# Trunk block mixing convolution, pooling and DFT branches with a squared-ReLU feed-forward

A Trainium2 kernel in Tile, and a series of changes to it. Each change is traced through the code, then its result is given.

The kernel keeps 1280 token columns in tagged slots of the pool "big" and multiplies fp32 data as high and low F32R parts, with three matmuls per product in `passes`. Gated convolution, pooling and DFT terms are summed into `M[k]`, split by `merged_split`, and projected into `H` with a running sum of squares. The feed-forward stage forms seven block products per tile (P1 to P7) in two-bank "z" tiles with four slots, spills their squared-ReLU combinations to `t_d`, and reads them back through `load2` and `prepare2` for the second product. A last stage turns sums of squares into `rb2`, gates `H` in `first_gate`, and scales and stores the output. Tile derives the semaphores from the accesses, SP issues in program order, and each tag's `bufs` limits how many of its tiles live at once.

## The inputs

The reference program's inputs, by name, type and shape:

~~~text
x_prompt: float32 [1, 256, 1024]
x_sample: float32 [1, 1024, 1024]
p_prompt: float32 [1, 1, 256, 256]
p_sample: float32 [1, 1, 1024, 256]
norm_mix_g: float32 [1, 1024]
w_in: float32 [1, 1024, 7168]
b_gate: float32 [1, 3072]
pool_w: float32 [1, 4, 256, 256]
pool_scale: float32 [1, 1024]
conv_w: float32 [1, 31, 1024]
conv_b: float32 [1, 1024]
conv_ln_g: float32 [1, 1024]
conv_ln_b: float32 [1, 1024]
conv_out_w: float32 [1, 1024, 1024]
fnet_w: float32 [1, 4, 256, 256]
w_o: float32 [1, 1024, 1024]
norm_ff_g: float32 [1, 1024]
w_ff1: float32 [1, 1024, 4096]
w_ff2: float32 [1, 4096, 1024]
norm_ple_g: float32 [1, 1024]
w_ple_gate: float32 [1, 1024, 1024]
w_ple_proj: float32 [1, 256, 1024]
final_norm_g: float32 [1024]
~~~

## The kernel

This version passes the check below. Parts that the changes do not touch are left out, as marked.

~~~python
from collections import deque
import numpy as np
import concourse.bass as bass
import concourse.tile as tile
from concourse import mybir
F32 = mybir.dt.float32
F32R = mybir.dt.float32r
AF = mybir.ActivationFunctionType
ALU = mybir.AluOpType
P = 128
KT = 8
S = 1024
R = 256
T = S + R
SLOT = 1288
WIDE = 1328
GAP = 15
TAPS = 31
HT = (TAPS + 1) // 2
HV = 664
HC = 648
NH = T // 2
HB = ((0, 0, 320), (512, 320, 320))
NB = ((0, 512), (512, 512), (1024, 256))
EW, OW = 642, 638
EPS = 1e-6
V_GMIX, V_GFF, V_GPLE, V_GFIN, V_BG, V_PS, V_CB, V_LG, V_LB, V_CWT = 0, 8, 16, 24, 32, 56, 64, 72, 80, 88
NV = V_CWT + KT * TAPS
NEDGE = 4 * 40
NCONST = NV + P + 10 + 1 + 4 + NEDGE
class Weights:
    def __init__(self, nc, pool, units):
        self.nc, self.pool, self.units = nc, pool, units
        self.raw, self.split = {}, {}
        self.loaded = self.prepared = self.at = 0
    def load(self, upto, parts=1):
        todo = []
        while self.loaded < min(upto, len(self.units)):
            i = self.loaded
            if self.units[i][1] is not None:
                self.raw[i] = self.pool.tile([P, 1024], F32, tag="wr", bufs=2, name=f"wr{i}")
# ... lines 42 to 50 left out
    def load_into(self, tiles):
        for t in tiles:
            self.nc.sync.dma_start(out=t[:, :1024], in_=self.units[self.loaded][1])
            self.raw[self.loaded] = t[:, :1024]
            self.loaded += 1
    def prepare_parts(self, parts):
        raw = self.raw.pop(self.prepared)
        hi, lo = self.operands()
        for c in range(0, 1024, 1024 // parts):
            cols = slice(c, c + 1024 // parts)
            self.nc.vector.tensor_copy(out=hi[:, cols], in_=raw[:, cols])
            self.nc.vector.tensor_tensor(out=lo[:, cols], in0=raw[:, cols], in1=hi[:, cols].bitcast(F32),
                                         op=ALU.subtract)
            yield
    def operands(self):
        i = self.prepared
        self.prepared += 1
        self.split[i] = tuple(self.pool.tile([P, 1024], F32R, tag=t, bufs=3, name=f"{t}{i}") for t in ("wh", "wl"))
        return self.split[i]
    def prepare(self, upto):
        nc = self.nc
        while self.prepared < min(upto, len(self.units)):
            i = self.prepared
            self.load(i + 1)
            raw = self.raw.pop(i)
            eng = self.units[i][0]
            hi, lo = self.operands()
            if eng in "dq":
                nc.vector.tensor_copy(out=hi, in_=raw)
            else:
                nc.scalar.activation(out=hi, in_=raw, func=AF.Copy)
            (nc.gpsimd if eng in "pq" else nc.vector).tensor_tensor(
                out=lo, in0=raw, in1=hi[:, :].bitcast(F32), op=ALU.subtract)
    def next(self, ahead=2, loads=3):
        i = self.at
        self.at += 1
        self.prepare(i + 1 + ahead)
        self.load(i + loads + ahead)
        return self.split.pop(i)
def trunk_tile(tc, nc, a):
    from contextlib import ExitStack
    with ExitStack() as ctx:
        _trunk(ctx, tc, nc, a)
def _trunk(ctx, tc, nc, a):
    from contextlib import ExitStack
    cp = ctx.enter_context(tc.tile_pool(name="const", bufs=1))
    wp = ctx.enter_context(tc.tile_pool(name="wts", bufs=2))
    bp = ctx.enter_context(tc.tile_pool(name="big", bufs=1))
    dp = ctx.enter_context(tc.tile_pool(name="spill", bufs=1, space=bass.MemoryType.DRAM))
    psum = {}
    def psum_pools(stack, n, **pools):
        psum.clear()
        for name, (banks, bufs) in pools.items():
            pool_ = stack.enter_context(tc.tile_pool(name=f"{name}{n}", bufs=bufs, space=bass.MemoryType.PSUM,
                                                     reuse_waits="tile"))
            psum[name] = pool_, banks
    stage_psum = ExitStack()
    psum_pools(stage_psum, 0, mm=(3, 2), sm=(1, 2))
    ctx.enter_context(tc.manual_schedule(engines={mybir.EngineType.SP}))
    dve, act, pe, pool, sp = nc.vector, nc.scalar, nc.tensor, nc.gpsimd, nc.sync
    BUFS = dict(R=16, F=8, v=2, c=2, q=2, s=3)
    count = [0]
    def slot(tag, dt=F32, name="x"):
        count[0] += 1
        cols = WIDE if tag in "vc" else SLOT
        return bp.tile([P, cols], dt, tag=tag, bufs=BUFS[tag], name=f"{name}{count[0]}")
    def spill(cols, name):
        count[0] += 1
        return dp.tile([P, cols], F32, tag=f"{name}{count[0]}", name=f"d_{name}{count[0]}")
    def psum_tile(tag):
        count[0] += 1
        pool_, banks = psum[tag]
        return pool_.tile([P, 512 * banks], F32, tag=tag, name=f"{tag}{count[0]}")
    def mm_psum():
        return psum_tile("mm")
    def sm_psum():
        return psum_tile("sm")
    def f32(ap):
        return ap.bitcast(F32)
    cst = cp.tile([P, NCONST], F32, name="cst")
    o = NV
    ident = cst[:, o:o + P]
    o += P
    mhalf = cst[:, o:o + 10]
    o += 10
    ones_col = cst[:, o:o + 1]
    o += 1
    last_scale = cst[:, o:o + 4].rearrange("p (i s) -> p i s", i=2)
    o += 4
    edge = cst[:, o:o + NEDGE]
    mean_col = cp.tile([P, 1], F32, name="mean_col")
    dve.memset(mean_col, 1.0 / 1024.0)
    def vec(base, i):
        return cst[:, base + i:base + i + 1]
    bg = deque()
    def pump(budget):
        while bg and budget > 0:
            try:
                budget -= next(bg[0])
            except StopIteration:
                bg.popleft()
    def drain():
        pump(1e9)
    def passes(ps, w, x, wc, xo, blocks, first, last, between=None, resumed=False):
        (wh, wl), (xh, xl) = w, x
        for n, (ww, xx) in enumerate(((wh, xh), (wh, xl), (wl, xh))):
            for po, xb, size in blocks:
                ins = pe.matmul(ps[:, po:po + size], ww[:, wc:wc + P], xx[:, xo + xb:xo + xb + size],
                                start=first and n == 0, stop=last and n == 2, skip_group_check=resumed)
                if between:
                    next(between, None)
        return ins
    TB = tuple((b, b, n) for b, n in NB)
    def mtile(ps, w, xs, wcs, blocks=TB, xo=0, first=True, last=True):
        for j, (x, wc) in enumerate(zip(xs, wcs)):
            passes(ps, w, x, wc, xo, blocks, first and j == 0, last and j == len(xs) - 1)
    def split(src, tag, name, cols=T, lo_tag=None, eng=dve):
        hi = slot(tag, dt=F32R, name=name + "h")
        lo = slot(lo_tag or tag, dt=F32R, name=name + "l")
        act.activation(out=hi[:, :cols], in_=src[:, :cols], func=AF.Copy)
        eng.tensor_tensor(out=lo[:, :cols], in0=src[:, :cols], in1=f32(hi[:, :cols]), op=ALU.subtract)
        return hi, lo
    def half_operand(src, tag, name, eng=dve):
        t = slot(tag, dt=F32R, name=name)
        hi, lo = t[:, :NH], t[:, NH:2 * NH]
        act.activation(out=hi, in_=src, func=AF.Copy)
        eng.tensor_tensor(out=lo, in0=src, in1=f32(hi), op=ALU.subtract)
        return hi, lo
    def by_blocks(x):
        return x.rearrange("p (b c) -> p b c", c=NH // 2)
    def half_of(ps):
        return ps[:, :1024].rearrange("p (b c) -> p b c", c=512)[:, :, :NH // 2]
    def token_rsqrt(ss, lo=0, hi=T):
        n = (hi - lo) // P
        pc = sm_psum()
        for _ in token_sums(pc, ss, lo, hi):
            pass
        return rsqrt_of(pc, n)
    def token_sums(pc, ss, lo=0, hi=T):
        for j in range((hi - lo) // P):
            pe.matmul(pc[:, j:j + 1], ss[:, lo + j * P:lo + (j + 1) * P], ones_col, start=True, stop=True)
            yield
    def rsqrt_of(pc, n):
        count[0] += 1
        c = cp.tile([P, 10], F32, tag="cmp", bufs=2, name=f"cmp{count[0]}")
        r = cp.tile([P, 10], F32, tag="cmr", bufs=2, name=f"cmr{count[0]}")
        dve.tensor_scalar(out=c[:, :n], in0=pc[:, :n], scalar1=1.0 / 1024.0, scalar2=EPS,
                          op0=ALU.mult, op1=ALU.add)
        pool.tensor_tensor(out=r[:, :n], in0=c[:, :n], in1=mhalf[:, :n], op=ALU.pow)
        return r
    def token_rows(r, dst, lo=0, hi=T, by_dma=True):
        n = (hi - lo) // P
        if by_dma:
# ... lines 204 to 206 left out
            rt = cp.tile([10, P], F32, tag="cmt", bufs=1, name=f"cmt{count[0]}")
            act.activation(out=rt[:n, :], in_=ps[:n, :P], func=AF.Copy)
            d = dp.tile([1, T], F32, tag=f"rt{count[0]}", name=f"d_rt{count[0]}")
# ... lines 210 to 212 left out
        for j0 in range(0, n, 4):
# ... lines 214 to 218 left out
            act.activation(out=dst[:, lo + j0 * P:lo + (j0 + m) * P], in_=ps[:, :m * P], func=AF.Copy)
    def token_stat(ss, dst, by_dma=True):
        token_rows(token_rsqrt(ss), dst, by_dma=by_dma)
    def stat_steps(ss, dst, k0, k1):
        r = []
        return {k0: lambda: r.append(token_rsqrt(ss)), k1: lambda: token_rows(r[0], dst)}
# ... lines 225 to 242 left out
    def row_tile(name):
        count[0] += 1
        return cp.tile([P, T], F32, tag="rb", bufs=1, name=f"{name}_{count[0]}")
    wpool = wp
    W = Weights(nc, wpool, units)
    K8 = [k * P for k in range(KT)]
    def pool_raw(b, tag):
        t = slot(tag, name="wpr")
        sp.dma_start(out=t[:, :1024], in_=a["w_pool"][b])
        return t
    PARTS = (slice(0, 512), slice(512, T)), (slice(0, T),)
# ... lines 254 to 264 left out
    F = []
# ... lines 266 to 276 left out
    def square(k):
        if k == 0:
            act.activation(out=ss[:, :T], in_=F[k][:, :T], func=AF.Square)
        else:
# ... lines 281 to 285 left out
            dve.tensor_tensor(out=ss[:, :T], in0=ss[:, :T], in1=sq[:, :T], op=ALU.add)
    def proj(ps, w, i, k, between=None):
        passes(ps, w, ph[k], k * 512 + (i % 4) * P, 0, TB, k == 0, k == 1, between)
    prj = {}
    def proj_out(i, ps):
        st = slot("R" if i < 5 else "s", name="prj")
        act.activation(out=st[:, :T], in_=ps[:, :T], func=AF.Copy)
        prj[i] = st
    def proj_spill(i):
        sp.dma_start(out=proj_d[:, i * T:(i + 1) * T], in_=prj.pop(i)[:, :T])
# ... lines 296 to 308 left out
    def channel_map_out(g, pm_, ps_):
        t = slot("cv"[g % 2], dt=F32R, name="mw")
        for src, h, l, n in ((pm_[:, :512], t[:, :512], t[:, 512:1024], 512),
                             (ps_[:4], mid[0][:4, g * 256:(g + 1) * 256], mid[1][:4, g * 256:(g + 1) * 256], 256)):
            act.activation(out=h, in_=src, func=AF.Copy)
            dve.tensor_tensor(out=l, in0=src, in1=f32(h), op=ALU.subtract)
        mw_t.append(t)
    def xn_scale(k):
        dve.scalar_tensor_tensor(out=F[k][:, :T], in0=F[k][:, :T], scalar=vec(V_GMIX, k), in1=rb,
                                 op0=ALU.mult, op1=ALU.mult)
    def pool_slots():
        return slot("R", dt=F32R, name="wph"), slot("R", dt=F32R, name="wpl")
    def pool_split(raw, hi, lo):
        dve.tensor_copy(out=hi[:, :1024], in_=raw[:, :1024])
        dve.tensor_tensor(out=lo[:, :1024], in0=raw[:, :1024], in1=f32(hi[:, :1024]), op=ALU.subtract)
# ... lines 324 to 353 left out
    def map_step(g, w):
        return g, *channel_map(g, w, sm_psum(), sm_psum()[:, :256])
    xnh = []
    def xn_hi(k):
        hi = slot("R", dt=F32R, name="xnh")
        xnh.append(hi)
        return act.activation(out=hi[:, :T], in_=F[k][:, :T], func=AF.Copy)
    def xn_lo(k, eng=dve):
        lo = slot("R", dt=F32R, name="xnl")
        ins = eng.tensor_tensor(out=lo[:, :T], in0=F[k][:, :T], in1=f32(xnh[k][:, :T]), op=ALU.subtract)
        X.append((xnh[k], lo))
        return ins
    E = mybir.EngineType
# ... lines 367 to 402 left out
        def proj_tile(i):
            ps = mm_psum()
            proj(ps, w, i, 0)
            proj(ps, w, i, 1)
            return ps
# ... lines 408 to 503 left out
    msp_d = dp.tile([16, 1024], F32, tag="msp", name="d_msp")
# ... lines 505 to 526 left out
    def pooled(i, u):
# ... lines 528 to 550 left out
        yield 1.8
    def pair(xs, blocks=TB, between=()):
        between = dict(between)
        ws = [W.next(), W.next(1)]
# ... lines 555 to 574 left out
    def up_evac(i, ps):
        u = slot("v", name="up")
        for c0, c1 in ((0, 8), (1032, 1040), (1296, 1304)):
            pool.memset(u[:, c0:c1], 0.0)
        act.activation(out=u[:, 8:1032], in_=ps[:, :S], func=AF.Copy)
        act.activation(out=u[:, 1040:1296], in_=ps[:, S:T], func=AF.Copy)
        return u
    gate_d = []
    def gate(i):
        ps = single()
        st = slot("s", name="gt")
        act.activation(out=st[:, :T], in_=ps[:, :T], func=AF.Sigmoid, bias=vec(V_BG, i))
        d = spill(T, "gate")
        act.dma_start(out=d, in_=st[:, :T])
        gate_d.append(d)
    Z = []
    def zsplit(k):
        Z.append(split(F[k], "svcqFFFF"[k], "z", lo_tag="svcqFFFs"[k]))
        yield 1.4
# ... lines 594 to 625 left out
    EB = ((0, 0, 322), (512, 322, 320))
    OB = ((0, 0, 320), (512, 320, 318))
    u_d = {}
    def u_evac(key, ps, blocks, cols):
# ... lines 630 to 634 left out
        if key == ("e", "sp"):
            d = dp.tile([16, EW], F32, tag="usp", name="d_usp")
# ... lines 637 to 662 left out
    C = [None] * 8
    lsum = []
    pair_w = cp.tile([P, KT, HT], F32, name="pair_w")
# ... lines 666 to 708 left out
    def swish_splits():
        while free and waiting:
            SW.append(split(C[waiting.popleft()], "R", "sw"))
            yield 1.4
    def layernorm():
        t = lsum[0]
        mu = slot("v", name="mu")
        def mean():
            for b, n in NB:
                ps = sm_psum()
                pe.matmul(ps[:, :n], mean_col.to_broadcast([P, P]), t[:, b:b + n], start=True, stop=True)
                act.activation(out=mu[:, b:b + n], in_=ps[:, :n], func=AF.Copy)
# ... lines 721 to 774 left out
    def reload(d, tag="s", name="rl", cols=T, dt=F32):
        t = slot(tag, dt=dt, name=name)
        (pool if dt == F32R else sp).dma_start(out=t[:, :cols], in_=d)
        return t
    X = SW
    M = [None] * 8
    D = [None] * 4
    def dft_load(i, tag):
        D[i] = slot(tag, dt=F32R, name="dft")
        pool.dma_start(out=D[i], in_=a["dft"][i])
    def contribute(m, gt, product):
        if M[m] is None:
            M[m] = slot("F", name="m")
            product(M[m])
        else:
            product(gt)
            dve.tensor_tensor(out=M[m][:, :T], in0=M[m][:, :T], in1=gt[:, :T], op=ALU.add)
    def conv_out(m, ps, gt):
        contribute(m, gt, lambda d: dve.tensor_tensor(
            out=d[:, :T], in0=ps[:, :T], in1=gt[:, :T], op=ALU.mult))
    def pool_out(m, r, gt):
        contribute(m, gt, lambda d: dve.scalar_tensor_tensor(
            out=d[:, :T], in0=r[:, :T], scalar=vec(V_PS, m), in1=gt[:, :T], op0=ALU.mult, op1=ALU.mult))
    MW, UP = {}, {}
    def m_load(g):
        t = MW[g] = slot("v", dt=F32R, name="mw")
        pool.dma_start(out=t[:, :1024], in_=mw_d[g])
        pool.dma_start(out=t[:16, 1024:1280], in_=msp_d[:, g * 256:(g + 1) * 256])
    def u_load(par, g):
        UP[(par, g)] = reload(u_d[(par, g)], "c", "u" + par, 2 * (EW if par == "e" else OW), F32R)
    def usp_load():
        nonlocal usp
        usp = slot("R", dt=F32R, name="usp")
        pool.dma_start(out=usp[:16, :EW], in_=u_d[("e", "sp")])
    usp = None
    PAIRS = ((("e", 0), ("e", 128)), (("e", 256), ("e", 384)), (("e", 512), ("o", 0)),
# ... lines 811 to 833 left out
    def last_tokens(g, loc, ps):
# ... lines 835 to 845 left out
        last = loc["last"] = cp.tile([P, 8], F32, tag="last", bufs=2, name=f"last{count[0]}")
        if g == 0:
            last_evac(last, ps)
    def last_evac(last, ps):
        for ct in range(2):
            dve.tensor_tensor(
                out=last[:, 4 * ct:4 * ct + 4].rearrange("p (i s) -> p i s", i=2),
                in0=ps[:, 2 * ct:2 * ct + 2, None].to_broadcast([P, 2, 2]), in1=last_scale, op=ALU.mult)
    ungated, gated = deque(), deque()
    def gate_mult(eng):
        m, y, gt = ungated.popleft()
        eng.tensor_tensor(out=y[:, :T], in0=y[:, :T], in1=gt[:, :T], op=ALU.mult)
        gated.append((m, y))
    def gate_add():
        m, y = gated.popleft()
        dve.tensor_tensor(out=M[m][:, :T], in0=M[m][:, :T], in1=y[:, :T], op=ALU.add)
# ... lines 862 to 865 left out
        def tab(i, o0, n):
            return D[i][:, o0:o0 + n], D[i + 1][:, o0:o0 + n]
        def terms(out, *ts):
            for j, (key, (hi, lo)) in enumerate(ts):
                (th, oh), (tl, ol) = loc[g][key]
                for n, (t, off, c) in enumerate(((th, oh, hi), (tl, ol, hi), (th, oh, lo))):
                    pe.matmul(out, t[:, off + ct * P:off + (ct + 1) * P], c,
                              start=j == 0 and n == 0, stop=j == len(ts) - 1 and n == 2)
# ... lines 874 to 908 left out
    def step_load(kind, m):
        if kind == "conv":
            return reload(gate_d[8 + m], "s", "gt")
        return reload(pooled_d[m], "vc"[m % 2], "pl"), reload(gate_d[m], "q", "gt")
    loc = [{} for _ in range(4)]
    ahead = deque(step_load(*s) for s in steps[:2])
    for n, (kind, m) in enumerate(steps):
        if n + 2 < len(steps):
            ahead.append(step_load(*steps[n + 2]))
        now = ahead.popleft()
        if kind == "pool":
            pool_out(m, *now)
            continue
# ... lines 922 to 926 left out
        if m == 7:
            first = channel_dft(0, loc[0])
            inside.update({0: lambda: (usp_load(), dft_load(0, "R")),
                           1: lambda: dft_load(1, "R"),
                           2: lambda: (dft_load(2, "R"), dft_load(3, "R"))})
            inside.update({k: lambda: next(first) for k in range(4, KT)})
        if m == 0:
            pss = pair(X)
# ... lines 935 to 937 left out
    MG = [[None] * KT, [None] * KT]
    def merged_split(k, half, eng=dve):
        MG[half][k] = half_operand(M[k][:, half * NH:half * NH + NH], "R", "mg", eng)
    bs = row_tile("bs")
    with tc.manual_schedule(engines={E.PE, E.DVE, E.Activation, E.Pool}):
        for _ in first:
            pass
        dve.tensor_tensor(out=now[:, :T], in0=ps[:, :T], in1=now[:, :T], op=ALU.mult)
        gated.append((7, now))
        for g in range(3):
            if g < 2:
                m_load(g + 2)
            pos = [position_dft(2 * g + ct, loc) for ct in range(2)]
            chan = channel_dft(g + 1, loc[g + 1])
            for c in "0000C00C1C011C+1C111":
                if c == "+":
                    gate_mult(pool)
                    gate_add()
                else:
                    next(chan if c == "C" else pos[int(c)])
            for _ in chan:
                pass
            if g == 2:
                for k in range(2):
                    for half in range(2):
                        merged_split(k, half, (dve, pool)[k])
            next(pos[1])
            gate_mult(pool)
            if g < 2:
                gate_add()
        pos = [position_dft(6 + ct, loc) for ct in range(2)]
        for _ in range(6):
            next(pos[0])
        merged_split(2, 0)
        merged_split(2, 1)
        gate_add()
        next(pos[0])
        gate_mult(pool)
        for _ in range(6):
            next(pos[1])
        merged_split(3, 0)
        merged_split(3, 1)
        gate_add()
        next(pos[1])
        gate_mult(pool)
        for k in range(4, KT):
            if k > 5:
                gate_add()
            merged_split(k, 0)
        for k in range(4, KT):
            merged_split(k, 1)
    H = [None] * 8
    HALF = (slice(0, NH), slice(NH, T))
    h_d = [spill(T, "h") for _ in range(KT)]
    def half_square(ss, h, half, first):
        cols = HALF[half]
        if first:
            act.activation(out=ss[:, cols], in_=h[:, cols], func=AF.Square)
            return
        sq = slot("q", name="hsq")
        act.activation(out=sq[:, :NH], in_=h[:, cols], func=AF.Square)
        dve.tensor_tensor(out=ss[:, cols], in0=ss[:, cols], in1=sq[:, :NH], op=ALU.add)
    def residual(i, half):
        x = slot("s", name="x")
        sp.dma_start(out=x[:, :NH], in_=a["xT"][i][:, HALF[half]])
        return x
    def h_evac(i, half, ps, x):
        cols = HALF[half]
        if half == 0:
            H[i] = slot("F", name="h")
        dve.tensor_tensor(out=by_blocks(H[i][:, cols]), in0=half_of(ps), in1=by_blocks(x[:, :NH]), op=ALU.add)
        act.dma_start(out=h_d[i][:, cols], in_=H[i][:, cols])
        half_square(ss, H[i], half, i == 0)
    def normed(k, half):
        cols = HALF[half]
        dve.scalar_tensor_tensor(out=H[k][:, cols], in0=H[k][:, cols], scalar=vec(V_GFF, k), in1=rb[:, cols],
                                 op0=ALU.mult, op1=ALU.mult)
    OPS = {n: [None] * 4 for n in ("B11", "B21", "B22", "T1", "T2", "T3", "T4")}
    ss = slot("c", name="hss")
    with tc.manual_schedule(engines={E.PE}):
        for half in range(2):
            pss, ws, xs = [], [], []
            for i in range(8):
                xs.append(residual(i, half))
                if i < 2:
                    ws.append(W.next())
                    pss.append(mm_psum())
                    if i == 0:
                        continue
                    for k in range(10):
                        for n in range(2):
                            j = k - 2 * n
                            if 0 <= j < KT:
                                passes(pss[n], ws[n], MG[half][j], K8[j], 0, HB, j == 0, j == KT - 1)
                    for n in range(2):
                        h_evac(n, half, pss[n], xs[n])
                else:
                    w = W.next()
                    ps = mm_psum()
                    for j in range(KT):
                        passes(ps, w, MG[half][j], K8[j], 0, HB, j == 0, j == KT - 1)
                    h_evac(i, half, ps, xs[i])
                if half and i == 1:
# ... lines 1041 to 1044 left out
                if half and i >= 3:
                    for k in {3: (0, 4), 4: (1, 5), 5: (2, 6), 6: (3, 7)}.get(i, ()):
                        normed(k, 0)
                        OPS["B21" if k > 3 else "B11"][k % 4] = half_operand(H[k][:, HALF[0]], "R", "xn")
        stage_psum.close()
        stage_psum = ExitStack()
        psum_pools(stage_psum, 1, z=(2, 4))
        z_psum = lambda: psum_tile("z")
        t_d = {n: spill(16 * NH, n.lower()) for n in OPS}
        ring = [0]
        def weight_split(src):
            ring[0] += 1
            t = wpool.tile([P, 1024], F32R, tag=("wh", "wl")[ring[0] % 2], bufs=3, name=f"wx{ring[0]}")
            hi, lo = t[:, :512], t[:, 512:]
            act.activation(out=hi, in_=src, func=AF.Copy)
            dve.tensor_tensor(out=lo, in0=src, in1=f32(hi), op=ALU.subtract)
            return hi, lo
        def pair_raw(i):
            if i == 0:
                r = [slot("v", name="wr") for _ in range(2)]
            else:
                count[0] += 1
                r = [wpool.tile([P, 1024], F32, tag="wr", bufs=2, name=f"wr{count[0]}_{n}") for n in range(2)]
            for n in range(2):
                sp.dma_start(out=r[n][:, :1024], in_=a["w_ff1"][i + 16 * n])
            return [r[n // 2][:, (n % 2) * 512:(n % 2 + 1) * 512] for n in range(4)]
        def add(out, x, y, op=ALU.add):
            dve.tensor_tensor(out=out, in0=x, in1=y, op=op)
        def pair_weights(i):
            a11, a12, a21, a22 = pair_raw(i)
            w = {}
            def make(n):
                if n == "P1":
                    w[n] = weight_split(a11)
                elif n == "P2":
                    w[n] = weight_split(a12)
                elif n == "P5":
                    add(a21, a21, a22)
                    w[n] = weight_split(a21)
# ... lines 1084 to 1086 left out
                    w[n] = weight_split(a11)
                elif n == "P7":
                    w[n] = weight_split(a21)
                elif n == "P3":
                    add(a12, a12, a11, ALU.subtract)
                    w[n] = weight_split(a12)
                else:
                    w[n] = weight_split(a22)
                return w[n]
            return make
        SECOND = {"P1": "B11", "P2": "B21", "P3": "B22", "P4": "T4", "P5": "T1", "P6": "T2", "P7": "T3"}
        OPEN = ("P1", "P2", "P5")
        sequence = [(int(s[1]), "P" + s[0]) for s in "10 20 11 21 50 60 51 70 61 30 71 40 31 41".split()]
        sequence += [(i, n) for i in range(2, 16) for n in ("P1", "P5", "P6", "P2", "P7", "P3", "P4")]
        makers, made = {}, deque()
        prepared = 0
        def prepare(upto):
            nonlocal prepared
            while prepared < min(upto, len(sequence)):
                i, n = sequence[prepared]
                if i not in makers:
                    makers[i] = pair_weights(i)
                made.append(makers[i](n))
                prepared += 1
        Z, S_, out_x, out_y = {}, {}, {}, {}
        def square_relu(out, x):
            dve.scalar_tensor_tensor(out=out, in0=x, scalar=0.0, in1=x, op0=ALU.max, op1=ALU.mult)
        def keep(n, i, x):
            sp.dma_start(out=t_d[n][:, i * NH:(i + 1) * NH], in_=x)
        def evacuate(i, n):
            z = Z[i, "P5" if n in ("P5", "P3") else "P2" if n == "P2" else "P1"]
            if n == "P1":
                out_x[i] = slot("s", name="hx")
                act.activation(out=by_blocks(out_x[i][:, :NH]), in_=half_of(z), func=AF.Copy)
            elif n == "P2":
                x = out_x[i][:, :NH]
                add(by_blocks(x), half_of(z), by_blocks(x))
                square_relu(x, x)
                keep("B11", i, x)
            elif n == "P5":
                out_y[i] = slot("q" if i % 2 else "s", name="hy")
                act.activation(out=by_blocks(out_y[i][:, :NH]), in_=half_of(z), func=AF.Copy)
            elif n == "P6":
                act.activation(out=by_blocks(out_x[i][:, NH:T]), in_=half_of(z), func=AF.Copy)
            elif n == "P7":
                y = out_y[i][:, :NH]
                add(by_blocks(y), half_of(z), by_blocks(y))
                square_relu(y, y)
                keep("B22", i, y)
            elif n == "P3":
                x = out_x[i][:, NH:T]
                add(by_blocks(x), half_of(z), by_blocks(x))
                square_relu(x, x)
            else:
                b11, b12, b22, b21 = (t[:, c] for t in (out_x[i], out_y[i]) for c in HALF)
                act.activation(out=by_blocks(b21), in_=half_of(z), func=AF.Relu)
                act.activation(out=b21, in_=b21, func=AF.Square)
                t = slot("F", name="ht")
                t1, t2 = t[:, :NH], t[:, NH:T]
                add(t1, b12, b11, ALU.subtract)
                keep("T1", i, t1)
                add(b12, b22, b12, ALU.subtract)
                keep("T3", i, b12)
                add(t2, b22, t1, ALU.subtract)
                keep("T2", i, t2)
                keep("B21", i, b21)
                add(b11, b21, t2, ALU.subtract)
                keep("T4", i, b11)
        def product(i, n, w, between=()):
            if n in OPEN:
                Z[i, n] = z_psum()
            z = Z[i, "P5" if n in ("P5", "P3") else "P2" if n == "P2" else "P1"]
            for k in range(4):
                passes(z, w, OPS[SECOND[n]][k], k * P, 0, HB, n in OPEN and k == 0, k == 3, resumed=n not in OPEN)
                if k in between:
                    between[k]()
            evacuate(i, n)
        def second_sums():
            nonlocal stat_ps, r
            stat_ps = z_psum()
            for _ in token_sums(stat_ps, ss, NH, T):
                pass
            r = rsqrt_of(stat_ps, 5)
        def second_rows():
            for j in range(5):
                c = 512 + j * P if j < 4 else P
                pe.matmul(stat_ps[:, c:c + P], r[:, j:j + 1].to_broadcast([P, P]), ident, start=True, stop=True)
            act.activation(out=rb[:, NH:NH + 512], in_=stat_ps[:, 512:1024], func=AF.Copy)
            act.activation(out=rb[:, NH + 512:T], in_=stat_ps[:, P:2 * P], func=AF.Copy)
            q = [(H[k][:, :NH], H[k][:, NH:T], H[k + 4][:, :NH], H[k + 4][:, NH:T]) for k in range(4)]
            for k in range(4):
                normed(k, 1)
                b11, b12, b21, b22 = q[k]
                add(b11, b12, b11, ALU.subtract)
                OPS["T1"][k] = half_operand(b11, "R", "xn")
            for k in range(4):
                normed(k + 4, 1)
                b11, b12, b21, b22 = q[k]
                add(b11, b22, b11, ALU.subtract)
                OPS["T2"][k] = half_operand(b11, "R", "xn")
            for k in range(4):
                b11, b12, b21, b22 = q[k]
                add(b12, b22, b12, ALU.subtract)
                OPS["T3"][k] = half_operand(b12, "v" if k < 2 else "c", "xn")
                add(b21, b21, b11, ALU.subtract)
            for k in range(4):
                OPS["B22"][k] = half_operand(q[k][3], "F", "xn")
            for k in range(4):
                OPS["T4"][k] = half_operand(q[k][2], "F" if k else "q", "xn")
        stat_ps = None
        AHEAD = 5
        for at, (i, n) in enumerate(sequence):
            prepare(at + 1 + AHEAD)
            hooks = {0: {3: second_sums}, 1: {2: second_rows}}.get(at, {})
            product(i, n, made.popleft(), hooks)
        SUMS = (("P1", "B11", 0, 0), ("P6", "T2", 0, 1), ("P7", "T3", 1, 1), ("P4", "T4", 1, 0),
                ("P2", "B21", 0, 0), ("P5", "T1", 1, 1), ("P3", "B22", 0, 1))
        S2, S3 = {}, {}
        steps2 = [(p, tp) for p in range(7) for tp in range(8)]
        def block(i, j, tp, t=None):
            if t is None:
                count[0] += 1
                t = wpool.tile([P, 1024], F32, tag="wr", bufs=2, name=f"wr{count[0]}")
            sp.dma_start(out=t, in_=a["w_ff2"][(i * 2 + j) * 8 + tp])
            return t
        raws2, ops2 = deque(), deque()
        def load2(n):
            p, tp = steps2[n]
            name, second = SUMS[p][:2]
            raw = {}
            raw["t"] = slot("s", name="tr")
            sp.dma_start(out=raw["t"][:, :T], in_=t_d[second][:, tp * T:(tp + 1) * T])
            if name == "P1":
                raw["a"] = block(0, 0, tp)
                S3[tp] = block(1, 0, tp, slot("R", name="s3")[:, :1024])
            elif name != "P7":
                raw["a"] = block(*{"P6": (1, 1), "P4": (1, 1), "P2": (0, 1), "P5": (0, 0), "P3": (0, 1)}[name], tp)
            raws2.append(raw)
        def prepare2(n):
            p, tp = steps2[n]
            name = SUMS[p][0]
            raw = raws2.popleft()
            x = [half_operand(raw["t"][:, c], "vc"[n % 2], "tx") for c in HALF]
            w = raw.get("a")
            if name == "P1":
                add(S3[tp], w, S3[tp], ALU.subtract)
            elif name == "P6":
                t = S2[tp] = slot("R", name="s2")[:, :1024]
                add(t, w, S3[tp], ALU.subtract)
                w = t
            elif name == "P7":
                w = S3.pop(tp)
            elif name == "P5":
                add(w, S2[tp], w)
            elif name == "P3":
                add(w, w, S2.pop(tp), ALU.subtract)
            count[0] += 1
            hi, lo = (wpool.tile([P, 1024], F32R, tag=t, bufs=3, name=f"{t}f{count[0]}") for t in ("wh", "wl"))
            act.activation(out=hi, in_=w, func=AF.Copy)
            dve.tensor_tensor(out=lo, in0=w, in1=f32(hi), op=ALU.subtract)
            ops2.append((x, (hi, lo)))
        loaded2 = prepared2 = 0
        ss = row_tile("hss")
        XP = [[None] * KT, [None] * KT]
        def scaled_half(k, half):
            t = slot("R", dt=F32R, name="hp")
            hi, lo = t[:, :NH], t[:, NH:T]
            h, g = H[k][:, HALF[half]], vec(V_GPLE, k)
            act.activation(out=hi, in_=h, func=AF.Copy, scale=g)
            dve.scalar_tensor_tensor(out=lo, in0=h, scalar=g, in1=f32(hi), op0=ALU.mult, op1=ALU.subtract)
            XP[half][k] = hi, lo
        for n, (p, tp) in enumerate(steps2):
            name, _, oh, th = SUMS[p]
            while loaded2 < min(n + 3, len(steps2)):
                load2(loaded2)
                loaded2 += 1
            while prepared2 < min(n + 2, len(steps2)):
                prepare2(prepared2)
                prepared2 += 1
            if p == 0 and 1 < tp < 6:
                for k in (2 * tp - 4, 2 * tp - 3):
                    H[k] = slot("F", name="h")
                    sp.dma_start(out=H[k][:, :T], in_=h_d[k])
            x, w = ops2.popleft()
            if tp == 0 and name in OPEN:
                Z = [z_psum() for _ in range(4)]
            for m in range(4):
                for t in range(2):
                    passes(Z[m], w, x[t], t * 512 + m * P, 0, HB, tp == 0 and t == 0 and name in OPEN,
                           tp == 7 and t == 1, resumed=name not in OPEN)
                if tp == 7:
                    h = by_blocks(H[4 * oh + m][:, HALF[th]])
                    add(h, half_of(Z[m]), h)
                    if name in ("P2", "P5", "P3"):
                        half_square(ss, H[4 * oh + m], th, m == 0 and name != "P3")
            if p == 4 and tp == 7:
                for k in range(4, KT):
                    half_square(ss, H[k], 0, False)
            if p == 5 and tp < 4:
                scaled_half(tp, 0)
                scaled_half(4 + tp, 0)
            if p == 6 and tp < 4:
                scaled_half(4 + tp, 1)
        for k in range(4):
            scaled_half(k, 1)
        stage_psum.close()
    psum_pools(ctx, 2, mm=(3, 2), sm=(1, 2))
    units = [("q", a["w_gate"][i]) for i in (0, 1, 2, 3, 4, 5, 6, 7, 0, 1)]
    W = Weights(nc, wpool, units + [("p", a["w_gate"][i]) for i in range(2, 7)])
    rb2 = slot("v", name="rb2")
    kept = {}
    fs = slot("q", name="fs")
    def gate_product(ps, w, blocks):
        for k in range(KT):
            for n, (wn, xn) in enumerate(((0, 0), (0, 1), (1, 0))):
                for po, half, xo, size in blocks:
                    pe.matmul(ps[:, po:po + size], w[wn][:, K8[k]:K8[k] + P], XP[half][k][xn][:, xo:xo + size],
                              start=k == 0 and n == 0, stop=k == KT - 1 and n == 2)
    def first_gate(i, ps, pj, blocks, lo, hi):
        t = slot("s", name="pg")
        for po, half, xo, m in blocks:
            c = half * NH + xo
            dve.tensor_tensor(out=t[:, c:c + m], in0=ps[:, po:po + m], in1=rb2[:, c:c + m], op=ALU.mult)
        act.activation(out=t[:, lo:hi], in_=t[:, lo:hi], func=AF.Sigmoid)
        yield
        dve.tensor_tensor(out=t[:, lo:hi], in0=t[:, lo:hi], in1=pj[:, lo:hi], op=ALU.mult)
        dve.tensor_tensor(out=H[i][:, lo:hi], in0=H[i][:, lo:hi], in1=t[:, lo:hi], op=ALU.add)
        yield
        fresh = [c for c in ((lo, min(hi, NH)), (max(lo, NH), hi)) if c[0] < c[1] and started.isdisjoint({c[1]})]
        for c0, c1 in fresh:
            started.add(c1)
            act.activation(out=fs[:, c0:c1], in_=H[i][:, c0:c1], func=AF.Square)
        rest = [c for c in ((lo, min(hi, NH)), (max(lo, NH), hi)) if c[0] < c[1] and c not in fresh]
        if not rest:
            yield
            return
        lo, hi = rest[0][0], rest[-1][1]
        sq = slot("q", name="hsq")
        act.activation(out=sq[:, lo:hi], in_=H[i][:, lo:hi], func=AF.Square)
        yield
        dve.tensor_tensor(out=fs[:, lo:hi], in0=fs[:, lo:hi], in1=sq[:, lo:hi], op=ALU.add)
    rb = row_tile("rb")
    started = set()
    A_, B_ = ((0, 0, 0, 320), (512, 0, 320, 320)), ((1024, 1, 0, S - NH),)
    turns = [(i, A_, 0, NH) for i in range(2)] + [(i, A_ + B_, 0, S) for i in range(2, 8)]
    turns += [(i, B_, NH, S) for i in range(2)]
    halves = []
    for n, (i, blocks, lo, hi) in enumerate(turns):
        pj = slot("s", name="pj")
        act.dma_start(out=pj[:, lo:hi], in_=proj_d[:, i * T + lo:i * T + hi])
        last = n == len(turns) - 1
        w = W.next(0, 4) if last else W.next()
        if n > 6:
            kept[i] = w
        ps = mm_psum()
        gate_product(ps, w, blocks)
        if n == 0:
            token_rows(token_rsqrt(ss, 0, NH), rb2, 0, NH)
        if n == 1:
            token_rows(token_rsqrt(ss, NH, T), rb2, NH, T)
        steps = first_gate(i, ps, pj, blocks, lo, hi)
        if not last:
            for _ in steps:
                pass
        if n == 3:
            pj2 = [slot("c", name="pj") for _ in range(2)]
# ... lines 1353 to 1355 left out
    with tc.manual_schedule(engines={E.PE, E.DVE, E.Activation, E.Pool}):
        next(steps)
        wk = slot("v", name="wk")
        tk = slot("s", name="tk")
# ... lines 1360 to 1362 left out
        def quarter(t, n):
            return t[:, (n % 4) * R:(n % 4 + 1) * R]
        def gate_a(n):
            t = quarter(tk, n)
            dve.tensor_tensor(out=t, in0=pss[n][:, :R], in1=rb2[:, S:T], op=ALU.mult)
            act.activation(out=t, in_=t, func=AF.Sigmoid)
        def gate_b(n):
            i = order[n]
            t = quarter(tk, n)
            h = H[i][:, S:T]
            dve.tensor_tensor(out=t, in0=t, in1=quarter(pj2[i // 4], i), op=ALU.mult)
            dve.tensor_tensor(out=h, in0=h, in1=t, op=ALU.add)
        def gate_c(n, eng, between=lambda: None):
            i = order[n]
            h = H[i][:, S:T]
# ... lines 1378 to 1383 left out
        def out_first(i, eng):
            y = H[i][:, :S]
            if eng is dve:
                dve.scalar_tensor_tensor(out=y, in0=y, scalar=vec(V_GFIN, i), in1=rb[:, :S],
                                         op0=ALU.mult, op1=ALU.mult)
            else:
                eng.tensor_tensor(out=y, in0=y, in1=rb[:, :S], op=ALU.mult)
            sp.dma_start(out=a["yT"][i][:, :S], in_=y)
# ... lines 1392 to 1439 left out
def _round12(x):
    m, e = np.frexp(x.astype(np.float32).astype(np.float64))
    return np.ldexp(np.round(m * 4096.0) / 4096.0, e).astype(np.float32)
# ... lines 1443 to 1446 left out
    def put(i, o, v):
        t[i, :, o:o + v.shape[1]] = v
# ... lines 1449 to 1484 left out
        def factor(size, t):
            cnt = min(t + h - 1, size - 1) - max(t - h, 0) + 1
            return win / cnt
# ... lines 1488 to 1495 left out
    def unit(w, m):
        return w.reshape(KT, P, m, P).transpose(2, 1, 0, 3).reshape(m, P, KT * P)
# ... lines 1498 to 1521 left out
    def cols_of(v, n):
        return v.reshape(n, P).T
# ... lines 1524 to 1533 left out
def kernel(**inputs):
# ... lines 1535 to 1538 left out
    aps = {k: nc.dram_tensor(f"in_{k}", v.shape, F32, kind="ExternalInput").ap() for k, v in arrays.items()}
    aps["yT"] = nc.dram_tensor("out_yT", (KT, P, T), F32, kind="ExternalOutput").ap()
# ... lines 1541 to 1546 left out
~~~

## The check

Each version is built for the chip and then run in the instruction-level simulator with its race detector on. The run must end, and the outputs must be finite and agree with the reference within bounds. A version can fail by a data race (a PSUM bank conflict among them), a semaphore race, a deadlock, NaN or inf, wrong values, a read of memory that it has not written, or a refusal by the build. The simulator fills memory that was never written with NaN and refuses most reads of bytes that still belong to an earlier tile. Tile gives a tile its slot at its first write; tiles of one tag take their slots in the order in which the code first writes them, while other ready work may be reordered; a deadlock over slots is found when the kernel is built.

## Change 1, to the kernel above

~~~diff
--- before.py
+++ after.py
@@ -1203,10 +1203,12 @@
                 ("P2", "B21", 0, 0), ("P5", "T1", 1, 1), ("P3", "B22", 0, 1))
         S2, S3 = {}, {}
         steps2 = [(p, tp) for p in range(7) for tp in range(8)]
-        def block(i, j, tp, t=None):
-            if t is None:
-                count[0] += 1
+        def block(i, j, tp, tag="wr"):
+            count[0] += 1
+            if tag == "wr":
                 t = wpool.tile([P, 1024], F32, tag="wr", bufs=2, name=f"wr{count[0]}")
+            else:
+                t = slot(tag, name="wr")[:, :1024]
             sp.dma_start(out=t, in_=a["w_ff2"][(i * 2 + j) * 8 + tp])
             return t
         raws2, ops2 = deque(), deque()
@@ -1218,7 +1220,7 @@
             sp.dma_start(out=raw["t"][:, :T], in_=t_d[second][:, tp * T:(tp + 1) * T])
             if name == "P1":
                 raw["a"] = block(0, 0, tp)
-                S3[tp] = block(1, 0, tp, slot("R", name="s3")[:, :1024])
+                raw["b"] = block(1, 0, tp, "q")
             elif name != "P7":
                 raw["a"] = block(*{"P6": (1, 1), "P4": (1, 1), "P2": (0, 1), "P5": (0, 0), "P3": (0, 1)}[name], tp)
             raws2.append(raw)
@@ -1229,24 +1231,25 @@
             x = [half_operand(raw["t"][:, c], "vc"[n % 2], "tx") for c in HALF]
             w = raw.get("a")
             if name == "P1":
-                add(S3[tp], w, S3[tp], ALU.subtract)
+                t = S3[tp] = slot("R", name="s3")
+                add(t[:, :1024], w, raw["b"], ALU.subtract)
             elif name == "P6":
-                t = S2[tp] = slot("R", name="s2")[:, :1024]
-                add(t, w, S3[tp], ALU.subtract)
-                w = t
+                t = S2[tp] = slot("R", name="s2")
+                add(t[:, :1024], w, S3[tp][:, :1024], ALU.subtract)
+                w = t[:, :1024]
             elif name == "P7":
-                w = S3.pop(tp)
+                w = S3.pop(tp)[:, :1024]
             elif name == "P5":
-                add(w, S2[tp], w)
+                add(w, S2[tp][:, :1024], w)
             elif name == "P3":
-                add(w, w, S2.pop(tp), ALU.subtract)
+                add(w, w, S2.pop(tp)[:, :1024], ALU.subtract)
             count[0] += 1
             hi, lo = (wpool.tile([P, 1024], F32R, tag=t, bufs=3, name=f"{t}f{count[0]}") for t in ("wh", "wl"))
             act.activation(out=hi, in_=w, func=AF.Copy)
             dve.tensor_tensor(out=lo, in0=w, in1=f32(hi), op=ALU.subtract)
             ops2.append((x, (hi, lo)))
         loaded2 = prepared2 = 0
-        ss = row_tile("hss")
+        ss = slot("q", name="hss")
         XP = [[None] * KT, [None] * KT]
         def scaled_half(k, half):
             t = slot("R", dt=F32R, name="hp")
@@ -1278,7 +1281,7 @@
                     h = by_blocks(H[4 * oh + m][:, HALF[th]])
                     add(h, half_of(Z[m]), h)
                     if name in ("P2", "P5", "P3"):
-                        half_square(ss, H[4 * oh + m], th, m == 0 and name != "P3")
+                        half_square(ss, H[4 * oh + m], th, (name, m) == ("P5", 0))
             if p == 4 and tp == 7:
                 for k in range(4, KT):
                     half_square(ss, H[k], 0, False)
@@ -1325,7 +1328,6 @@
         act.activation(out=sq[:, lo:hi], in_=H[i][:, lo:hi], func=AF.Square)
         yield
         dve.tensor_tensor(out=fs[:, lo:hi], in0=fs[:, lo:hi], in1=sq[:, lo:hi], op=ALU.add)
-    rb = row_tile("rb")
     started = set()
     A_, B_ = ((0, 0, 0, 320), (512, 0, 320, 320)), ((1024, 1, 0, S - NH),)
     turns = [(i, A_, 0, NH) for i in range(2)] + [(i, A_ + B_, 0, S) for i in range(2, 8)]
~~~

The second `w_ff2` block of each P1 step now loads into a "q" slot with `S3[tp]` formed in a fresh "R" slot, `ss` moves to tag "q", `half_square`'s first-write condition becomes `("P5", 0)`, and the later `rb` tile is dropped. Two things are to be checked: whether each half of `ss` is written before `half_square` adds into it, and whether two "q" slots suffice for `raw["b"]`, `hsq`, `ss` and `fs`.

`half_square` squares straight into `ss` only when `first` is true; otherwise it writes `hsq`, and `dve.tensor_tensor` reads `ss[:, cols]` and adds. In `SUMS`, "P2" has `th` 0 while "P5" and "P3" have 1. The condition `(name, m) == ("P5", 0)` therefore gives one first write, to columns 640 to 1279. The earliest call on this `ss`, at p = 4, tp = 7, m = 0 under "P2", passes false and reads columns 0 to 639, which nothing has written.

The eight `raw["b"]` tiles share the two "q" slots, and each is finished by its `add` in `prepare2`. At "P2" `hsq` takes one slot and `ss` the other. `fs` follows the last `hsq`, and turn 1's `hsq` follows `ss`, so two slots suffice.

That reuse fixes what the bad read meets. `ss` gets its slot by the very add that reads it, and the slot's last owner is a `w_ff2` block. The simulator refuses bytes that still belong to that block. A chip would add stale weights to the sum of squares.

Verdict: it reads memory that it has not written, or goes out of bounds.

Result: the version read memory that it had not written, or went out of bounds.

~~~text
RuntimeError: Attempt to read data for sbuf tensor hss748_12443 (id: 897) accessed memory that's potentially conflicting with
  - wr814_12818 (line 116, 
~~~

## Change 2, to the kernel above

~~~diff
--- before.py
+++ after.py
@@ -1246,7 +1246,7 @@
             dve.tensor_tensor(out=lo, in0=w, in1=f32(hi), op=ALU.subtract)
             ops2.append((x, (hi, lo)))
         loaded2 = prepared2 = 0
-        ss = row_tile("hss")
+        ss = slot("q", name="hss")
         XP = [[None] * KT, [None] * KT]
         def scaled_half(k, half):
             t = slot("R", dt=F32R, name="hp")
@@ -1325,7 +1325,6 @@
         act.activation(out=sq[:, lo:hi], in_=H[i][:, lo:hi], func=AF.Square)
         yield
         dve.tensor_tensor(out=fs[:, lo:hi], in0=fs[:, lo:hi], in1=sq[:, lo:hi], op=ALU.add)
-    rb = row_tile("rb")
     started = set()
     A_, B_ = ((0, 0, 0, 320), (512, 0, 320, 320)), ((1024, 1, 0, S - NH),)
     turns = [(i, A_, 0, NH) for i in range(2)] + [(i, A_ + B_, 0, S) for i in range(2, 8)]
~~~

The sum-of-squares tile `ss` of the second product stage is taken from tag "q" instead of `row_tile`, and the last stage reuses the earlier `rb` instead of allocating its own. Two things are to be checked: whether the two "q" slots serve `ss`, `hsq` and `fs` in their first-write order without a circular wait, and whether the earlier `rb` still owns its slot wherever the last stage uses it.

`half_square` writes `ss` directly for P2 with m = 0 and for P5 with m = 0, so `ss` takes a "q" slot first; its 1288 columns cover T = 1280. The other 3 + 4 + 3 + 4 = 14 calls each write one `hsq` on `act`, read by the `dve` add that follows. That add needs only `ss` and its `hsq`, so the second slot carries all fourteen in turn. `fs`, first written in turn 0, inherits that slot. `ss` is last read by `token_rsqrt(ss, NH, T)` in turn 1, which stands before that turn's `first_gate` and waits for none of its tiles. The `hsq` of turn 1 then takes the slot of `ss`, and no wait leads back.

`row_tile` has a single slot, `tag="rb", bufs=1`. Both requests for it that stood after `second_rows`, `ss = row_tile("hss")` and `rb = row_tile("rb")`, are gone. `normed`, `second_rows` and `out_first` now name one tile, and neither request competes for its slot. Tile orders a later write of that tile behind the reads in `normed`.

Verdict: it passes the check.

Result: the version passed the check.

## Change 3, to the kernel above

~~~diff
--- before.py
+++ after.py
@@ -1203,10 +1203,12 @@
                 ("P2", "B21", 0, 0), ("P5", "T1", 1, 1), ("P3", "B22", 0, 1))
         S2, S3 = {}, {}
         steps2 = [(p, tp) for p in range(7) for tp in range(8)]
-        def block(i, j, tp, t=None):
-            if t is None:
-                count[0] += 1
+        def block(i, j, tp, tag="wr"):
+            count[0] += 1
+            if tag == "wr":
                 t = wpool.tile([P, 1024], F32, tag="wr", bufs=2, name=f"wr{count[0]}")
+            else:
+                t = slot(tag, name="wr")[:, :1024]
             sp.dma_start(out=t, in_=a["w_ff2"][(i * 2 + j) * 8 + tp])
             return t
         raws2, ops2 = deque(), deque()
@@ -1218,7 +1220,7 @@
             sp.dma_start(out=raw["t"][:, :T], in_=t_d[second][:, tp * T:(tp + 1) * T])
             if name == "P1":
                 raw["a"] = block(0, 0, tp)
-                S3[tp] = block(1, 0, tp, slot("R", name="s3")[:, :1024])
+                raw["b"] = block(1, 0, tp, "q")
             elif name != "P7":
                 raw["a"] = block(*{"P6": (1, 1), "P4": (1, 1), "P2": (0, 1), "P5": (0, 0), "P3": (0, 1)}[name], tp)
             raws2.append(raw)
@@ -1229,17 +1231,18 @@
             x = [half_operand(raw["t"][:, c], "vc"[n % 2], "tx") for c in HALF]
             w = raw.get("a")
             if name == "P1":
-                add(S3[tp], w, S3[tp], ALU.subtract)
+                t = S3[tp] = slot("R", name="s3")
+                add(t[:, :1024], w, raw["b"], ALU.subtract)
             elif name == "P6":
-                t = S2[tp] = slot("R", name="s2")[:, :1024]
-                add(t, w, S3[tp], ALU.subtract)
-                w = t
+                t = S2[tp] = slot("R", name="s2")
+                add(t[:, :1024], w, S3[tp][:, :1024], ALU.subtract)
+                w = t[:, :1024]
             elif name == "P7":
-                w = S3.pop(tp)
+                w = S3.pop(tp)[:, :1024]
             elif name == "P5":
-                add(w, S2[tp], w)
+                add(w, S2[tp][:, :1024], w)
             elif name == "P3":
-                add(w, w, S2.pop(tp), ALU.subtract)
+                add(w, w, S2.pop(tp)[:, :1024], ALU.subtract)
             count[0] += 1
             hi, lo = (wpool.tile([P, 1024], F32R, tag=t, bufs=3, name=f"{t}f{count[0]}") for t in ("wh", "wl"))
             act.activation(out=hi, in_=w, func=AF.Copy)
@@ -1278,7 +1281,7 @@
                     h = by_blocks(H[4 * oh + m][:, HALF[th]])
                     add(h, half_of(Z[m]), h)
                     if name in ("P2", "P5", "P3"):
-                        half_square(ss, H[4 * oh + m], th, m == 0 and name != "P3")
+                        half_square(ss, H[4 * oh + m], th, (name, m) == ("P5", 0))
             if p == 4 and tp == 7:
                 for k in range(4, KT):
                     half_square(ss, H[k], 0, False)
@@ -1325,7 +1328,6 @@
         act.activation(out=sq[:, lo:hi], in_=H[i][:, lo:hi], func=AF.Square)
         yield
         dve.tensor_tensor(out=fs[:, lo:hi], in0=fs[:, lo:hi], in1=sq[:, lo:hi], op=ALU.add)
-    rb = row_tile("rb")
     started = set()
     A_, B_ = ((0, 0, 0, 320), (512, 0, 320, 320)), ((1024, 1, 0, S - NH),)
     turns = [(i, A_, 0, NH) for i in range(2)] + [(i, A_ + B_, 0, S) for i in range(2, 8)]
~~~

The second `w_ff2` block of each P1 step now loads into a "q" slot with `S3[tp]` formed in a fresh "R" slot, `half_square`'s first-write condition becomes `("P5", 0)`, and the later `rb` tile is dropped. Two things are to be checked: whether the `rb` used afterwards still owns the one "rb" slot that `ss` also takes, and whether each half of `ss` is written before `half_square` adds into it.

`row_tile` has one slot, `tag="rb", bufs=1`. With `rb = row_tile("rb")` gone, `out_first` reads the same `rb` tile as `normed`, which keeps the slot until that read. `ss = row_tile("hss")` stays and needs the slot at its first write, the `dve` add of P2 with m = 0. That add waits while its `hsq` fills one "q" slot; m = 1 fills the second, and m = 2 wants a third of two.

`rb2` comes from `token_rsqrt(ss, ...)`, so `first_gate` cannot drain the "mm" tiles of turns 0 and 1, and turn 2 wants a third of two. `out_first` reads `H[i]` after `first_gate` has added to it. So `ss` waits for `rb`, and the release of `rb` waits for `ss`: the circle is closed.

The one true `first` for this `ss` is now P5, m = 0, with `th` 1: columns 640 to 1279. P2's add reads columns 0 to 639 unwritten, a second fault. The slot circle is met first, since it is found when the kernel is built, before any simulated read.

Verdict: it deadlocks.

Result: the version deadlocked.

~~~text
DeadlockException: Deadlock detected!
Tile hss_748_12443 (needed by I-14982, InstTensorTensor from kernel.py::999) is waiting for a slot of tag 'rb' of pool 'const' (bufs=1); all of that tag's slots are held by rb_575_8324.
Tile hsq998_15012 (needed by I-15013, InstActivation from kernel.py::998) is waiting for a slot of tag 'q' of pool 'big' (bufs=2); all of that tag's slots are held by hsq996_14980, hsq997_14996.
Tile mm1122_16312 (needed by I-16313, InstMatmult from kernel.py::1306) is waiting for a slot of tag 'mm' of pool 'mm2' (bufs=2); all of that tag's slots are held by mm1107_16148, mm1114_16229.
If the tiles on a line above must be live at the same time, raise bufs= for their tag or give some of them another tag.
  line 1543, in kernel: with tile.TileContext(nc) as tc:
~~~
